# Encoder layer with windowed attention, bidirectional RWKV mixing and output projection

A Trainium2 kernel in Tile, and a series of changes to it. Each change is traced through the code, then its result is given.

The kernel records its instructions in a `Plan`, which derives dependencies from the buffers that each operation reads and writes, simulates the five engines with a cost model, and issues the operations in the resulting order under `manual_schedule`. Three phases follow one another: the projections of the attention branch, then attention together with the RWKV inputs of group 0, then a loop over `steps` that runs the two directions of the RWKV recurrence in eight chunks per step while later steps are prepared. Both branches leave their results in the DRAM tiles `mixd`, where each of the five blocks has four token tiles with eight slots of 128 channels. The output projection multiplies each slot by a block of `wo` in a split of high and low parts. Tiles 0 to 15 get seven slots into `part` during the loop and the eighth slot in a closing pass, and tiles 16 to 19 are finished in one go.

## The inputs

The reference program's inputs, by name, type and shape:

~~~text
x_prompt: float32 [1, 2048, 1024]
x_sample: float32 [1, 512, 1024]
norm_g: float32 [1, 1024]
w_in: float32 [1, 1024, 4224]
shift_mu: float32 [1, 2176]
w0: float32 [1, 2, 512]
w_up: float32 [1, 2, 64, 512]
a0: float32 [1, 2, 512]
a_up: float32 [1, 2, 64, 512]
k_k: float32 [1, 512]
k_a: float32 [1, 512]
r_k: float32 [1, 8, 64]
lnx_g: float32 [1, 512]
lnx_b: float32 [1, 512]
q_norm_g: float32 [1, 64]
k_norm_g: float32 [1, 64]
rpb: float32 [1, 8, 15, 31]
w_out: float32 [1, 1024, 1024]
~~~

## The kernel

This version passes the check below. Parts that the changes do not touch are left out, as marked.

~~~python
import numpy as np
import concourse.bass as bass
import concourse.bass_isa as bass_isa
import concourse.tile as tile
from concourse import mybir
F32 = mybir.dt.float32
F32R = mybir.dt.float32r
F16 = mybir.dt.float16
I32 = mybir.dt.int32
AF = mybir.ActivationFunctionType
ALU = mybir.AluOpType
AX = mybir.AxisListType
PSUM = bass.MemoryType.PSUM
DRAM = bass.MemoryType.DRAM
NTOK = 2560
NTILE = 20
HALF_C = 0.5 * float(np.exp(-0.5))
LN_2_14 = float(14.0 * np.log(2.0))
NEG = -1.0e30
IN_NAMES = [
    "x", "wr", "wa", "wo", "ng", "mu", "up", "w0", "a0", "kk", "ka", "rk", "lg", "lb", "gq", "gk",
    "b_top", "b_mid", "b_bot", "b_smp", "ident", "mask", "sgn", "smask", "blk",
]
def tile_order():
    t = np.arange(NTOK).reshape(5, 8, 4, 16).transpose(0, 2, 1, 3)
    return t.reshape(-1)
def score_masks():
    s = np.arange(64)[:, None]
    t = np.arange(64)[None, :]
    before = (s < t).astype(np.float32)
    upto = {0: (s <= t).astype(np.float32), 1: ((63 - s) >= t).astype(np.float32)}
    out = np.zeros((2, 128, 128), np.float32)
    for d in range(2):
        out[d, :64, :64] = before
        out[d, :64, 64:] = -upto[d]
        out[d, 64:, :64] = before
        out[d, 64:, 64:] = upto[d]
    return np.ascontiguousarray(out.transpose(1, 0, 2))
# ... lines 39 to 60 left out
def layouts(inp):
# ... lines 62 to 73 left out
    res = {
# ... lines 75 to 81 left out
        "gq": np.tile(a["q_norm_g"][0], 2)[:, None], "gk": np.tile(a["k_norm_g"][0], 2)[:, None],
# ... lines 83 to 85 left out
        "smask": np.tile(np.concatenate([np.zeros(1), np.ones(64)]).astype(np.float32), (128, 8)),
# ... lines 87 to 91 left out
    def __init__(self, buf, steps, arr, dt):
        self.buf, self.steps, self.arr, self.dt = buf, steps, arr, dt
    @property
    def shape(self):
        return self.arr.shape
    def __getitem__(self, idx):
        return Ref(self.buf, self.steps + (lambda a: a[idx],), self.arr[idx], self.dt)
    def first_partition(self):
        return (self.arr.ctypes.data - self.buf.arr.ctypes.data) // self.buf.arr.strides[0]
    def rearrange(self, pat, **sizes):
        return Ref(self.buf, self.steps + (lambda a: a.rearrange(pat, **sizes),), view_rearrange(self.arr, pat, sizes),
                   self.dt)
    def to_broadcast(self, shape):
        shape = list(shape)
        return Ref(self.buf, self.steps + (lambda a: a.to_broadcast(shape),), np.broadcast_to(self.arr, shape), self.dt)
    def bitcast(self, dt):
        return Ref(self.buf, self.steps + (lambda a: a.bitcast(dt),), self.arr, dt)
    def real(self):
        a = self.buf.real()[:]
        for f in self.steps:
            a = f(a)
        return a
# ... lines 114 to 141 left out
    def __init__(self, make, shape, dt, psum, prior):
        super().__init__(self, (), np.empty(shape, np.dtype("V%d" % mybir.dt.size(dt))), dt)
        self.make, self.psum, self.prior, self.tile = make, psum, prior, None
        self.wrote, self.read, self.before, self.closed = [], [], [], False
    def real(self):
        if self.tile is None:
            self.tile = self.make()
        return self.tile
class Plan:
    ENGINES = ("tensor", "vector", "scalar", "gpsimd", "sync")
    NOTICE = {"tensor": {"tensor": 0.0, "vector": 0.2, "scalar": 0.2, "gpsimd": 0.2, "sync": 0.19},
# ... lines 153 to 156 left out
    def __init__(self, tc):
        self.tc, self.ops, self.boost = tc, [], 0
    def pool(self, bufs=1, **kw):
        return PlanPool(self, self.tc.alloc_tile_pool(bufs=bufs, **kw), kw.get("space") == PSUM, bufs)
    def engine(self, name):
        return PlanEngine(self, name)
    def add(self, eng, call, args, kw):
        out = kw["out"] if "out" in kw else args[0]
        writes = [a for a in (out, kw.get("accum_out")) if isinstance(a, Ref)]
# ... lines 166 to 168 left out
        for r in reads:
            op.deps.update(q for q, arr in r.buf.wrote if not q.done and (r.buf.psum or overlap(arr, r.arr)))
        for r in writes:
            b = r.buf
            op.deps.update(q for q, arr in b.wrote + b.read if not q.done and (b.psum or overlap(arr, r.arr)))
        for refs, wr in ((reads, False), (writes, True)):
            for r in refs:
                b = r.buf
                if b.closed:
                    raise RuntimeError("a tile is used after its slot went to another one")
                if b.prior is not None:
                    b.before = [q for q, _ in b.prior.wrote + b.prior.read]
                    b.prior.closed, b.prior = True, None
                if wr and b.psum:
                    op.deps.update(q for q in b.before if not q.done)
                    b.wrote, b.read = [(op, r.arr)], []
                elif wr:
                    op.deps.update(q for q in b.before if not q.done)
                    b.wrote = [u for u in b.wrote if not same(u[1], r.arr)] + [(op, r.arr)]
                    b.read = [u for u in b.read if not same(u[1], r.arr)]
                else:
                    b.read.append((op, r.arr))
        op.deps.discard(op)
        self.ops.append(op)
        return op
    @staticmethod
    def cost(eng, call, out, reads, kw):
        n = int(np.prod(out.shape[1:]))
        psum = any(r.buf.psum for r in reads)
        if eng == "tensor":
            if call == "transpose" or reads[0].dt != F32:
                return max(n * (2 if call == "transpose" else 1), 60) / 2400.0 + 0.0025
            return max(4 * n, 60) / 2400.0 + 0.005
        if eng == "sync":
            return 0.46
        pointers = sum(1 for r in reads if int(np.prod(r.shape[1:])) == 1)
        if eng == "scalar":
            return 0.053 + n * 0.00083 + (0.0 if psum else 0.042) + 0.093 * pointers
        if eng == "gpsimd":
            if call == "partition_all_reduce":
                return 0.38
            return 0.14 + n * 0.00212 if call == "tensor_tensor" else 0.07 + n * 0.001
        if call == "reciprocal":
            return 0.06 + n * 0.0065
        n = max([n] + [int(np.prod(r.shape[1:])) for r in reads])
        two = call not in ("tensor_copy", "tensor_scalar", "memset")
        return (0.068 + n * (0.00104 if two or psum else 0.00052) + (0.061 if n > 1 else 0) * pointers)
    def run(self):
        import heapq
        ops = self.ops
        for op in ops:
            op.left = 0
            for q in op.deps:
                if not q.done:
                    op.left += 1
                    q.users.append(op)
        clock = dict.fromkeys(self.ENGINES, 0.0)
        future = {e: [] for e in self.ENGINES}
        ready = {e: [] for e in self.ENGINES}
        ready["full"] = []
        array = ArrayClock()
        dma = 0.0
        def release(op):
            t = max([0.0] + [q.end + self.NOTICE[q.eng][op.eng] for q in op.deps if q.end is not None])
            heapq.heappush(future[op.eng], (t, op.prio, op.n, op))
        for op in ops:
            if op.left == 0:
                release(op)
        left = len(ops)
        order = []
        while left:
            best = None
            for e in self.ENGINES:
                while future[e] and future[e][0][0] <= clock[e]:
                    t, p, n, op = heapq.heappop(future[e])
                    heapq.heappush(ready["full" if e == "tensor" and op.full() else e], (p, n, op))
                some = ready[e] or e == "tensor" and ready["full"]
                start = clock[e] if some else future[e][0][0] if future[e] else None
                if start is not None and (best is None or start < best[0]):
                    best = (start, e)
            if best is None:
                raise RuntimeError("the plan's buffers wait for each other")
            start, e = best
            queue = ready[e]
            if e == "tensor" and ready["full"] and (not queue or ready["full"][0] < queue[0] or array.wants_full(start)):
                queue = ready["full"]
            if not queue:
                clock[e] = start
                continue
            op = heapq.heappop(queue)[2]
            op.start = start
            clock[e] = op.end = start + (array.run(start, op) if e == "tensor" else op.cost)
            if e == "sync":
                dma = max(dma, op.end + 0.65) + op.bytes() / 3.6e5
                op.end = dma + 0.95
            op.done = True
            order.append(op)
            left -= 1
            for u in op.users:
                u.left -= 1
                if u.left == 0:
                    release(u)
        with self.tc.manual_schedule():
            for op in order:
                op.issue(self.tc.nc)
        for op in ops:
            op.end = None
            op.deps, op.users = (), []
        self.ops = []
        return max(clock.values())
class ArrayClock:
    WINDOW = 4096 / 1200.0
    def __init__(self):
        self.fast, self.window, self.work = False, 0, {}
    def advance(self, start):
        w = int(start / self.WINDOW)
        while self.window < w:
            busy = self.work.pop(self.window, 0.0) / self.WINDOW
            self.fast = busy >= (0.41 if self.fast else 0.77)
            self.window += 1
    def wants_full(self, start):
        self.advance(start)
        if not self.fast:
            return True
        left = (self.window + 1) * self.WINDOW - start
        return self.work.get(self.window, 0.0) + 0.45 * left < 0.43 * self.WINDOW
    def run(self, start, op):
        self.advance(start)
        if op.args[0].first_partition():
            return 0.055
        cost, rows = op.cost * (1 if self.fast else 2), op.args[1].shape[0]
        x, end = start, start + cost
        while x < end:
            w = int(x / self.WINDOW + 1e-9)
            y = min(end, (w + 1) * self.WINDOW)
            self.work[w] = self.work.get(w, 0.0) + (y - x) * rows / 128.0
            x = y if y > x else end
        return cost
def same(a, b):
    return a.shape == b.shape and a.strides == b.strides and a.ctypes.data == b.ctypes.data
def overlap(a, b):
    try:
        return np.shares_memory(a, b, max_work=300)
    except np.exceptions.TooHardError:
        return True
class Op:
    __slots__ = ("n", "eng", "call", "args", "kw", "cost", "prio", "deps", "users", "left", "start", "end",
                 "done")
    def __init__(self, n, eng, call, args, kw, cost, prio):
        self.n, self.eng, self.call, self.args, self.kw, self.cost, self.prio = n, eng, call, args, kw, cost, prio
        self.deps, self.users, self.left, self.end, self.done = set(), [], 0, None, False
    def full(self):
        return self.args[1].shape[0] == 128 and not self.args[0].first_partition()
    def bytes(self):
        return next(a.arr.nbytes for a in self.args if isinstance(a, Ref))
    def issue(self, nc):
        real = lambda a: a.real() if isinstance(a, Ref) else a
        getattr(getattr(nc, self.eng), self.call)(*[real(a) for a in self.args],
                                                  **{k: real(v) for k, v in self.kw.items()})
class PlanEngine:
    def __init__(self, plan, name):
        self.plan, self.name = plan, name
    def __getattr__(self, call):
        return lambda *args, **kw: self.plan.add(self.name, call, args, kw)
class PlanPool:
    def __init__(self, plan, pool, psum, bufs):
        self.plan, self.pool, self.psum, self.bufs, self.turns = plan, pool, psum, bufs, {}
    def tile(self, shape, dt, name, tag=None, bufs=None):
        tag, bufs = tag or name, bufs or self.bufs
        turn = self.turns.setdefault(tag, [])
        b = Buf(lambda: self.pool.tile(shape, dt, tag=tag, name=name, bufs=bufs), shape, dt, self.psum,
                turn[-bufs] if len(turn) >= bufs else None)
        turn.append(b)
        return b
    def release(self):
        self.pool.release()
def encoder_layer(tc, x, wr, wa, wo, ng, mu, up, w0, a0, kk, ka, rk, lg, lb, gq, gk,
                  b_top, b_mid, b_bot, b_smp, ident, mask, sgn, smask, blk, y):
    plan = Plan(tc)
    T, V, S, G, D = (plan.engine(e) for e in Plan.ENGINES)
    biases = [b_top, b_mid, b_mid, b_bot, b_smp]
    cst = plan.pool(name="cst", bufs=1)
    dr = plan.pool(name="dr", bufs=1, space=DRAM)
    ps = plan.pool(name="ps", bufs=2, space=PSUM)
    def bank(tag, n=512):
        return ps.tile([128, n], F32, tag=tag, name=tag)
    def const(src, shape, name):
        t = cst.tile(shape, F32, name=name)
        D.dma_start(t, src)
        return t
# ... lines 359 to 361 left out
    ang = cst.tile([128, 8], F32, name="ang")
    V.scalar_tensor_tensor(out=ang, in0=ngt, scalar=-1.0, in1=ngt, op0=ALU.mult, op1=ALU.max)
    hmu = cst.tile([128, 17], F32, name="hmu")
    omu = cst.tile([128, 17], F32, name="omu")
    V.tensor_scalar(out=hmu, in0=mut, scalar1=0.5, scalar2=None, op0=ALU.mult)
    V.tensor_scalar(out=omu, in0=mut, scalar1=-1.0, scalar2=1.0, op0=ALU.mult, op1=ALU.add)
    def dram(shape, name, dt=F32):
        return dr.tile(shape, dt, name=name)
# ... lines 370 to 377 left out
    xd = [dram([2, 128, 8, 512], f"xd{b}", F16) for b in range(5)]
    mixd = [dram([4, 128, 8, 128], f"mix{b}") for b in range(5)]
    part = [dram([128, 1024], f"part{i}") for i in range(16)]
    def rsqrt(pool, v, n, tag):
        r = pool.tile([128, n], F32, tag="rsr" + tag, name="rsq_r")
        t = pool.tile([128, n], F32, tag="rst" + tag, name="rsq_t")
        V.tensor_scalar(out=r[:].bitcast(I32), in0=v[:].bitcast(I32), scalar1=1, scalar2=-1,
                        op0=ALU.logical_shift_right, op1=ALU.bitwise_xor)
        V.tensor_scalar(out=r[:].bitcast(I32), in0=r[:].bitcast(I32), scalar1=0x5F3759E0, scalar2=None, op0=ALU.add)
        for _ in range(4):
            V.tensor_tensor(out=t, in0=r, in1=r, op=ALU.mult)
            V.tensor_tensor(out=t, in0=t, in1=v, op=ALU.mult)
            V.tensor_scalar(out=t, in0=t, scalar1=-0.5, scalar2=1.5, op0=ALU.mult, op1=ALU.add)
            V.tensor_tensor(out=r, in0=r, in1=t, op=ALU.mult)
        return r
    def natural(ap):
        return ap.rearrange("p (r t c) -> p t r c", t=4, c=16)
    def tiled(ap):
        return ap.rearrange("p (t r c) -> p t r c", t=4, c=16)
    def wprep(pool, src, n, tag, stage=2, keep=2):
        w = pool.tile([128, 8, n], F32, tag=tag + "w", name="w_" + tag, bufs=stage)
        D.dma_start(w, src)
        am = pool.tile([128, 8], F32, tag=tag + "am", name="am")
        V.tensor_reduce(out=am, in_=w, op=ALU.max, axis=AX.X, apply_absolute_value=True)
        V.tensor_tensor(out=am, in0=am, in1=ang, op=ALU.mult)
        m1 = pool.tile([128, 4], F32, tag=tag + "m", name="m1", bufs=keep + 1)
# ... lines 404 to 407 left out
        gs = pool.tile([128, 8], F32, tag=tag + "gs", name="gs")
# ... lines 409 to 411 left out
        hi = pool.tile([128, 8, n], F16, tag=tag + "h", name="hi_" + tag, bufs=keep)
        lo = pool.tile([128, 8, n], F16, tag=tag + "l", name="lo_" + tag, bufs=keep)
# ... lines 414 to 417 left out
    xh = [xpool.tile([128, 8, 512], F16, name=f"xh{b}") for b in range(5)]
    xl = [xpool.tile([128, 8, 512], F16, name=f"xl{b}") for b in range(5)]
    apool = plan.pool(name="apool", bufs=1)
    kT = apool.tile([128, 4, NTOK], F32, name="kT")
    vsc = apool.tile([128, 2], F32, name="vsc")
    p1 = plan.pool(name="p1", bufs=2)
    if True:
        gqt = p1.tile([128, 1], F32, name="gqt", bufs=1)
        gkt = p1.tile([128, 1], F32, name="gkt", bufs=1)
        D.dma_start(gqt, gq)
        D.dma_start(gkt, gk)
        gq8 = p1.tile([128, 1], F32, name="gq8", bufs=1)
        V.tensor_scalar(out=gq8, in0=gqt, scalar1=0.125, scalar2=None, op0=ALU.mult)
        for b in range(5):
            xt = [None] * 4
            ss = p1.tile([128, 4], F32, tag="ss", name="ss")
            for j in range(4):
                xt[j] = p1.tile([128, 1024], F32, tag="xt", name="xt", bufs=4)
                D.dma_start(xt[j], x[4 * b + j])
                jk = p1.tile([128, 1024], F32, tag="jk", name="jk", bufs=1)
# ... lines 438 to 451 left out
        for gi, kind, e in [(g, kd, e) for g, kd in ((1, "k"), (2, "v"), (0, "q"), (3, "g")) for e in range(2)]:
# ... lines 453 to 455 left out
            if kind == "g":
                hs = p1.tile([128, 1], F32, tag="hs", name="hs")
                V.tensor_scalar(out=hs, in0=m1[:, 3:4], scalar1=0.5, scalar2=None, op0=ALU.mult)
            ec = slice(256 * e, 256 * e + 256)
            for b in range(5):
                if kind in "kq":
                    z = p1.tile([128, 4, 256], F32, tag="z", name="z", bufs=2)
                    ss = p1.tile([128, 16], F32, tag="ssq", name="ssq")
                for j in range(4):
# ... lines 465 to 470 left out
                    if kind in "kq":
                        S.activation(out=z[:, j], in_=pa, func=AF.Copy, scale=m1[:, 3:4])
                        sq = p1.tile([128, 256], F32, tag="sq", name="sq")
# ... lines 474 to 476 left out
                    elif kind == "v":
                        vt = p1.tile([128, 256], F32, tag="gz", name="vt", bufs=3)
                        S.activation(out=vt, in_=pa, func=AF.Copy, scale=2.0 ** -19)
                        dst = vad[b * 512:(b + 1) * 512, ec].rearrange("(r t c) e -> t r c e", t=4, c=16)
                        D.dma_start(dst[j], vt)
                    else:
                        gz = p1.tile([128, 256], F32, tag="gz", name="gz", bufs=3)
                        th = p1.tile([128, 256], F32, tag="sq", name="gth")
# ... lines 485 to 488 left out
                if kind in "kq":
# ... lines 490 to 493 left out
                    for p in range(2):
# ... lines 495 to 497 left out
                        if kind == "q":
                            qt = p1.tile([128, 512], F32, tag="qt", name="qt")
                            S.activation(out=qt, in_=pt, func=AF.Copy, scale=gq8)
                            D.dma_start(qtd[b][2 * e + p], qt)
                        else:
                            S.activation(out=natural(kT[:, 2 * e + p, b * 512:(b + 1) * 512]), in_=tiled(pt[:]),
                                         func=AF.Copy, scale=gkt)
    plan.run()
    p1.release()
    kkt = cst.tile([128, 4], F32, name="kkt")
    D.dma_start(kkt, kk)
    bkt = cst.tile([128, 128], F32, name="bkt")
    D.dma_start(bkt, blk)
    pool_keep = [5]
    def rwkv_weights(pool, gi):
        hi, lo, m1 = wprep(pool, wr[gi], 128, "wr", 1, pool_keep[0])
        return {"gi": gi, "p": (gi - 1) // 4, "part": "krvg"[(gi - 1) % 4] if gi else "l", "hi": hi, "lo": lo, "m1": m1}
    def rwkv_block(pool, take, W, b, xhb, xlb):
        pa = take()
        n = 0
        for wt, xx in (("lo", xhb), ("hi", xlb), ("hi", xhb)):
            for k in range(8):
                T.matmul(pa, W[wt][:, k], xx[k], start=n == 0, stop=n == 23)
                n += 1
        ub = pool.tile([128, 514], F32, tag="ub", name="ub", bufs=6)
        S.activation(out=natural(ub[:, 1:513]), in_=tiled(pa[:]), func=AF.Copy, scale=W["m1"][:, 3:4])
        last = W.pop("last", None)
        if last is None:
            G.memset(ub[:, 0:1], 0.0)
        else:
            G.tensor_copy(ub[:, 0:1], last[:, 512:513])
            G.tensor_copy(last[:, 513:514], ub[:, 1:2])
            shifted(pool, take, W, b - 1, last)
        if b < 3:
            W["last"] = ub
        else:
            G.memset(ub[:, 513:514], 0.0)
            shifted(pool, take, W, b, ub)
    def shifted(pool, take, W, b, ub):
        gi, p, part = W["gi"], W["p"], W["part"]
        temp = lambda shape, name: pool.tile(shape, F32, tag="sm", name=name, bufs=4)
        sm = temp([128, 512], "sm")
# ... lines 540 to 542 left out
        V.scalar_tensor_tensor(out=z, in0=sm, scalar=hmu[:, gi:gi + 1], in1=z, op0=ALU.mult, op1=ALU.add)
        if part == "l":
            S.activation(out=z[0:64], in_=z[0:64], func=AF.Tanh)
            D.dma_start(zl[b], z)
        elif part == "k":
# ... lines 548 to 552 left out
            s2 = pool.tile([2, 2, 512], F32, tag="ssq2", name="s2", bufs=1)
            for d in range(2):
                dst = s2[:, d].rearrange("p (c s) -> p c s", s=64)
                V.tensor_copy(dst[:, :, ::-1] if d else dst, pq[0:2].rearrange("p (c s) -> p c s", s=64))
                D.dma_start(ssd[p][b][d].rearrange("c h t -> h c t"), dst)
        elif part == "r":
            D.dma_start(zrk[p][b][0], z)
        elif part == "v":
            D.dma_start(zvg[p][b][0], z)
            for d in range(2):
# ... lines 563 to 568 left out
                for j in range(4):
                    T.transpose(pt[:, j * 128:(j + 1) * 128], z[:, j * 128:(j + 1) * 128], idt)
                vt = temp([128, 4, 128], "vt2")
                S.copy(out=vt[:].rearrange("p j d -> p (j d)"), in_=pt)
                D.dma_start(vtok[p][b][d].rearrange("(j s) d -> s j d", s=128), vt)
        else:
            th = temp([128, 512], "gth2")
            S.activation(out=th, in_=z, func=AF.Tanh, scale=0.5)
            V.scalar_tensor_tensor(out=z, in0=th, scalar=1.0, in1=z, op0=ALU.add, op1=ALU.mult)
            D.dma_start(zvg[p][b][1], z)
    p2 = plan.pool(name="p2", bufs=2)
    p3 = plan.pool(name="p3", bufs=2)
    def attention():
        for ct in range(4):
            w0c = (0, 8, 24, 32)[ct]
            vb = {}
            def vblock(g):
                if g not in vb:
                    st = p3.tile([128, 512], F32, tag="vst", name="vst", bufs=1)
                    src = vad[g * 256:(g + 1) * 256].rearrange("(r c) e -> r c e", c=64)
                    D.dma_start(st, src[:, w0c:w0c + 32])
                    h = p3.tile([128, 512], F16, tag="vh", name="vh", bufs=5)
                    l = p3.tile([128, 512], F16, tag="vl", name="vl", bufs=5)
                    S.copy(out=h, in_=st)
                    G.tensor_tensor(out=l, in0=st, in1=h, op=ALU.subtract)
                    vb[g] = (h, l)
                return vb[g]
            for rb in range(5):
                g0, ng_ = ((0, 3), (1, 4), (3, 4), (5, 3), (8, 2))[rb]
                nk = ng_ * 128
                blocks = [vblock(g0 + i) for i in range(ng_)]
                qt = p3.tile([128, 4, 128], F32, tag="qt", name="aqt")
                for p in range(4):
                    D.dma_start(qt[:, p], qtd[rb][p][:, ct * 128:(ct + 1) * 128])
                sg = p3.tile([128, 512], F32, tag="sg", name="asg", bufs=1)
                D.dma_start(sg, sgd[rb][ct])
                po = bank("o")
                sums = p3.tile([128, 8], F32, tag="sums", name="sums")
                for h in range(8):
# ... lines 608 to 611 left out
                    bt = p3.tile([128, 512], F32, tag="bt", name="bt", bufs=3)
                    D.dma_start(bt[:, 0:nk], biases[rb][ct, h])
                    m = p3.tile([128, 2], F32, tag="m", name="m", bufs=4)
                    V.tensor_tensor_reduce(out=bt[:, 0:nk], in0=sc[:, 0:nk], in1=bt[:, 0:nk], scale=1.0, scalar=-3e38,
# ... lines 616 to 618 left out
                    pe = p3.tile([128, 512], F32, tag="pe", name="pe")
# ... lines 620 to 624 left out
                    ph = p3.tile([128, 512], F16, tag="ph", name="ph")
                    pl = p3.tile([128, 512], F16, tag="pl", name="pl")
# ... lines 627 to 640 left out
                o = p3.tile([128, 512], F32, tag="o", name="ao")
# ... lines 642 to 644 left out
                G.tensor_tensor(out=o, in0=o, in1=sg, op=ALU.mult)
                pt = bank("tr")
                for i in range(4):
                    T.transpose(pt[:, i * 128:(i + 1) * 128], o[:, i * 128:(i + 1) * 128], idt)
                mx = p3.tile([128, 4, 128], F32, tag="o", name="amx")
                S.copy(out=mx[:].rearrange("p i q -> p (i q)"), in_=pt)
                D.dma_start(mixd[rb][ct][:, 3:7], mx)
    attention()
    Ws = [rwkv_weights(p2, gi) for gi in range(5)]
    for b in (4, 0, 1, 2, 3):
        for W in Ws:
            rwkv_block(p2, lambda: bank("acc"), W, b, [xh[b][:, k] for k in range(8)],
                       [xl[b][:, k] for k in range(8)])
    plan.run()
    p3.release()
    p2.release()
    apool.release()
    xpool.release()
    ps.release()
    ps3 = plan.pool(name="ps3", bufs=2, space=PSUM)
    c3 = plan.pool(name="c3", bufs=1)
    NJ, NAK, RK, NY = 4, 1, 2, 3
    p4 = plan.pool(name="p4", bufs=2)
    def bank3(tag="acc"):
        return ps3.tile([128, 512], F32, tag=tag, name="b_" + tag, bufs={"z": 2, "u": 2, "acc": 2, "inv": 1, "in": 1}[tag])
    def const3(src, shape, name):
        t = c3.tile(shape, F32, name=name)
        D.dma_start(t, src)
        return t
# ... lines 674 to 684 left out
    oka = c3.tile([128, 4], F32, name="oka")
    V.tensor_scalar(out=oka, in0=kat, scalar1=-1.0, scalar2=1.0, op0=ALU.mult, op1=ALU.add)
    rkb = c3.tile([128, 4, 128], F32, name="rkb")
# ... lines 688 to 690 left out
    for i in range(2):
        t = c3.tile([128, 8, 65], F32, name=f"s2_{i}")
# ... lines 693 to 695 left out
    for d in range(2):
        for i in range(3):
            t = c3.tile([128, 128], F32, name=f"st{d}_{i}")
# ... lines 699 to 711 left out
    def prep(p, d, b):
        J = {"p": p, "d": d, "b": b, "first": b in ((0, 4), (3, 4))[d]}
        rt = p4.tile([128, 8, 64], F32, tag="rt", name="rt", bufs=RK)
        kt = p4.tile([128, 8, 64], F32, tag="kt", name="kt", bufs=RK)
        upt = p4.tile([128, 128], F32, tag="upt", name="upt")
        D.dma_start(upt, up[:, d, p * 128:(p + 1) * 128])
        lw = p4.tile([128, 512], F32, tag="lw", name="lw", bufs=1)
# ... lines 719 to 729 left out
        tha = p4.tile([128, 8, 64], F32, tag="tha", name="tha", bufs=1)
        S.activation(out=tha, in_=chunks(pb[:]), func=AF.Tanh, scale=0.5, bias=a0t[:, i:i + 1])
        V.tensor_scalar(out=s2[:, :, 1:65], in0=s2[:, :, 1:65], scalar1=1.0, scalar2=None, op0=ALU.add)
        Em = p4.tile([128, 8, 65], F32, tag="Em", name="Em", bufs=1)
        flat = Em[:].rearrange("p c s -> p (c s)")
        V.tensor_tensor_scan(flat, smt, s2[:].rearrange("p c s -> p (c s)"), 0.0, ALU.mult, ALU.add)
        E = p4.tile([128, 8, 65], F32, tag="E", name="E", bufs=1)
        S.activation(out=E[:].rearrange("p c s -> p (c s)"), in_=flat, func=AF.Exp, scale=HALF_C)
        S.activation(out=flat, in_=flat, func=AF.Exp, scale=-HALF_C)
        J["g"] = gt = p4.tile([128, 8], F32, tag="gt", name="gt", bufs=6)
        G.tensor_copy(gt, Em[:, :, 64])
        J["QR"] = QR = p4.tile([128, 8, 2, 64], F32, tag="QR", name="QR", bufs=NJ)
        AK = p4.tile([128, 8, 2, 64], F32, tag="AK", name="AK", bufs=NAK)
        K = AK[:, :, 1, ::-1] if d else AK[:, :, 1]
# ... lines 744 to 759 left out
        J["SC"] = SC = p4.tile([128, 8, 2, 128], F32, tag="SC", name="SC", bufs=NJ)
# ... lines 761 to 770 left out
        J["AT"] = AT = p4.tile([128, 8, 128], F32, tag="AT", name="AT", bufs=NJ)
# ... lines 772 to 777 left out
    def inverse(jobs):
        p = jobs[0]["p"]
        ad = dr.tile([64, 1024], F32, tag="ad", name="ad", bufs=2)
# ... lines 781 to 786 left out
        mt = p4.tile([64, 32, 32], F32, tag="mt", name="mt", bufs=1)
        D.dma_start(mt[:].rearrange("p s t -> p (s t)"), ad)
        rs = p4.tile([64, 32], F32, tag="rs", name="rs")
# ... lines 790 to 793 left out
        nrs = p4.tile([64, 32], F32, tag="nrs", name="nrs")
        V.tensor_scalar(out=nrs, in0=rs, scalar1=-1.0, scalar2=None, op0=ALU.mult)
        X = p4.tile([64, 32, 32], F32, tag="X", name="X", bufs=1)
        tmp = p4.tile([64, 256], F32, tag="tmp", name="tmp", bufs=1)
# ... lines 798 to 808 left out
        td = dr.tile([2, 64, 1024], F32, tag="td", name="td", bufs=2)
        D.dma_start(td[0], X[:].rearrange("p s t -> p (s t)"))
        D.dma_start(td[1], mt[:].rearrange("p s t -> p (s t)"))
        for d, J in enumerate(jobs):
            SC = J["SC"]
            SU = units(SC[:])
# ... lines 815 to 818 left out
            t11 = p4.tile([32, 16, 32], F32, tag="t11", name="t11", bufs=1)
            D.dma_start(t11, t_[0])
            bs = p4.tile([64, 16, 32], F32, tag="bs", name="bs", bufs=1)
# ... lines 822 to 829 left out
            J["UV"] = UV = p4.tile([128, 8, 128], F32, tag="UV", name="UV", bufs=4)
            D.dma_start(UV[64:128], vtok[p][J["b"]][d].rearrange("(c s) d -> s c d", s=64))
    def next_state(d):
        turn[d] = (turn[d] + 1) % 3
        return sts[d][turn[d]]
    def chain_chunk(J, c, yt):
# ... lines 836 to 845 left out
        pz, pu = bank3("z"), bank3("u")
        if S0 is not None:
            T.matmul(pz[:, 0:128], QR[:, c].rearrange("p a s -> p (a s)"), S0, start=True, stop=False)
        for h in range(2):
            l0 = 64 * h
            T.matmul(pz[0:64, l0:l0 + 64], SC[64:128, c, h, 0:64], UV[64:128, c, l0:l0 + 64],
                     start=S0 is None, stop=S0 is None or h == 1)
        zs = p4.tile([64, 128], F32, tag=f"zs{d}", name="zs")
        S.copy(out=zs, in_=pz[0:64, 0:128])
# ... lines 855 to 861 left out
        S1 = next_state(d)
        scale = not (d == 1 and last_of_job)
        for l, q in halves:
            src = pu[l, 128:192]
# ... lines 866 to 870 left out
            elif scale:
                junk = p4.tile([128, 1], F32, tag="junk", name="junk", bufs=4)
# ... lines 873 to 877 left out
        for h in range(2):
            l0 = 64 * h
            T.matmul(pz[64:128, l0:l0 + 64], SC[:, c, h, 64:128], UV[:, c, l0:l0 + 64],
                     start=S0 is None, stop=S0 is None or h == 1)
        r0, y0 = 64 * (c % 2), (c // 2) * 128
        S.copy(out=yt[r0:r0 + 64, y0:y0 + 128], in_=pz[64:128, 0:128])
    def finish_job(J, t):
        p, b = J["p"], J["b"]
        if (p, b) not in ydone:
            ydone.add((p, b))
            D.dma_start(yd[p][b], t)
            return
        y1 = p4.tile([128, 512], F32, tag="fy", name="fy", bufs=1)
# ... lines 891 to 893 left out
        mean = p4.tile([128, 8], F32, tag="mean", name="mean")
# ... lines 895 to 899 left out
        var = p4.tile([128, 8], F32, tag="var", name="var")
# ... lines 901 to 904 left out
        vt = p4.tile([128, 512], F32, tag="fv", name="fv", bufs=1)
        gt = p4.tile([128, 512], F32, tag="fg", name="fg", bufs=1)
        D.dma_start(vt, zvg[p][b][0])
        D.dma_start(gt, zvg[p][b][1])
        pb = bank3("inv")
        rd = p4.tile([128, 2, 512], F32, tag="rd", name="rd", bufs=1)
        D.dma_start(rd, bd[p][b].rearrange("d p s -> p d s"))
        V.tensor_tensor(out=rd[:, 0], in0=rd[:, 0], in1=rd[:, 1], op=ALU.add)
        T.matmul(pb, rkb[:, p], rd[:, 0], start=True, stop=True)
        V.tensor_tensor(out=vt, in0=pb, in1=vt, op=ALU.mult)
        pt = bank3("inv")
        for j in range(4):
            T.transpose(pt[:, j * 128:(j + 1) * 128], t[:, j * 128:(j + 1) * 128], idt)
        yn = sq
        S.activation(out=yn, in_=pt, func=AF.Identity, scale=lgt[:, p:p + 1], bias=lbt[:, p:p + 1])
        G.tensor_tensor(out=yn, in0=yn, in1=vt, op=ALU.add)
        G.tensor_tensor(out=tiled(vt[:]), in0=natural(yn[:]), in1=natural(gt[:]), op=ALU.mult)
        D.dma_start(mixd[b][:, :, 7 if p == 3 else p].rearrange("j c t -> c j t"), vt[:].rearrange("c (j t) -> c j t", t=128))
    N = len(steps)
    J = {}
    def do_prep(n):
        if n < N:
            p, bs = steps[n]
            J[n] = [prep(p, d, bs[d]) for d in range(2)]
    def do_inverse(n):
        if n < N:
            inverse(J[n])
# ... lines 932 to 934 left out
    def feed(n):
        if n >= len(feeds):
            return
        p, b = feeds[n]
        if p not in Wp:
            Wp[p] = [rwkv_weights(p4, 1 + 4 * p + j) for j in range(4)]
        xx = []
        for i in range(2):
            for k in (0, 4):
                t = p4.tile([128, 4, 512], F16, tag="xx", name="xx", bufs=4)
# ... lines 945 to 948 left out
                       [xx[2 + k // 4][:, k % 4] for k in range(8)])
    def out_weights(ks, e):
        slots = [("wrh", 4)] * 4 + [("wrl", 4)] * 4 + [("ub", 6)] * 6
        ws = {}
        for k in ks:
            w = p4.tile([128, 512], F32, tag="sm", name="wst", bufs=4)
            D.dma_start(w, wo[:, (0, 1, 2, 4, 5, 6, 7, 3)[k], e * 512:(e + 1) * 512])
            if k == 7 and len(ks) > 1:
                both = p4.tile([128, 2, 512], F32R, tag="wrw", name="wo3", bufs=1)
                hi, lo = both[:, 0], both[:, 1]
            else:
                hi, lo = (p4.tile([128, 512], F32R, tag=t, name="wo_" + t, bufs=n)[:]
                          for t, n in (slots.pop(0), slots.pop(0)))
            S.copy(out=hi, in_=w)
            V.tensor_tensor(out=lo, in0=w, in1=hi.bitcast(F32), op=ALU.subtract)
            ws[k] = (hi, lo)
        return ws
    def out_tile(i, ks, ws, src, dst):
        k0, k1 = min(ks), max(ks) + 1
        m, mh, ml = (p4.tile([128, 8, 128], t, tag="xx", name=nm, bufs=4)[:, k0:k1]
                     for t, nm in ((F32, "mm"), (F32R, "mh"), (F32R, "ml")))
        D.dma_start(m, mixd[i // 4][i % 4][:, k0:k1])
        S.copy(out=mh, in_=m)
        V.tensor_tensor(out=ml, in0=m, in1=mh.bitcast(F32), op=ALU.subtract)
        for e, w in ws.items():
            ec = slice(e * 512, e * 512 + 512)
            xt = p4.tile([128, 512], F32, tag="sm", name="xr", bufs=4)
            D.dma_start(xt, src[:, ec])
            pa = bank3("in")
            n = 0
            for a_, w_ in ((ml, 0), (mh, 1), (mh, 0)):
                for k in ks:
                    T.matmul(pa, a_[:, k - k0], w[k][w_], start=n == 0, stop=n == 3 * len(ks) - 1)
                    n += 1
            V.tensor_tensor(out=xt, in0=pa, in1=xt, op=ALU.add)
            D.dma_start(dst[:, ec], xt)
    units = [(e, i) for e in range(2) for i in ([*range(16), 16, 17, 18, 19] if e == 0 else [16, 17, 18, 19, *range(16)])]
    ow = {}
    def out_ahead(count):
        for _ in range(count):
            if not units:
                return
            e, i = units.pop(0)
            if e not in ow:
                ow[e] = out_weights(list(range(8)), e)
            if i < 16:
                out_tile(i, list(range(7)), {e: ow[e]}, x[i], part[i])
            else:
                out_tile(i, list(range(8)), {e: ow[e]}, x[i], y[i])
    do_prep(0)
    do_inverse(0)
    feed(0)
    do_prep(1)
    for n in range(N):
        plan.boost = 3000
        ys = [p4.tile([128, 512], F32, tag="yt", name="yt", bufs=NY) for _ in range(2)]
        for c in range(8):
            chain_chunk(J[n][0], c, ys[0])
            chain_chunk(J[n][1], 7 - c, ys[1])
        plan.boost = 0
        for d in range(2):
            finish_job(J[n][d], ys[d])
        do_inverse(n + 1)
        do_prep(n + 2)
        feed(n + 1)
        if n >= 14:
            out_ahead(7)
    out_ahead(len(units))
    last = {0: out_weights([7], 0), 1: ow[1]}
    for b in (1, 2, 0, 3):
        for i in range(4 * b, 4 * b + 4):
            out_tile(i, [7], last, part[i], y[i])
    plan.run()
    p4.release()
    c3.release()
    ps3.release()
    for pool in (dr, cst):
        pool.release()
def kernel(**inputs):
# ... lines 1028 to 1030 left out
    nc = bacc.Bacc("TRN2", target_bir_lowering=False, num_devices=1)
    arrays, args = {}, []
    for name in IN_NAMES:
        arrays[f"in_{name}_dram"] = host[name]
        args.append(nc.dram_tensor(f"in_{name}_dram", host[name].shape, mybir.dt.from_np(host[name].dtype),
                                   kind="ExternalInput").ap())
    args.append(nc.dram_tensor("out_0_dram", (NTILE, 128, 1024), F32, kind="ExternalOutput").ap())
    with tile.TileContext(nc) as tc:
        encoder_layer(tc, *args)
    r = run_bass_kernel_spmd(nc, [arrays], core_ids=[0])
    got = np.asarray(r.results[0]["out_0_dram"]).reshape(NTOK, 1024)
# ... lines 1042 to 1045 left out
~~~

## The check

Each version is built for the chip and then run in the instruction-level simulator with its race detector on. The run must end, and the outputs must be finite and agree with the reference within bounds. A version can fail by a data race (a PSUM bank conflict among them), a semaphore race, a deadlock, NaN or inf, wrong values, a read of memory that it has not written, or a refusal by the build. The simulator fills memory that was never written with NaN and refuses most reads of bytes that still belong to an earlier tile. Tile gives a tile its slot at its first write; tiles of one tag take their slots in the order in which the code first writes them, while other ready work may be reordered; a deadlock over slots is found when the kernel is built.

## Change 1, to the kernel above

~~~diff
--- before.py
+++ after.py
@@ -312,7 +312,7 @@
     except np.exceptions.TooHardError:
         return True
 class Op:
-    __slots__ = ("n", "eng", "call", "args", "kw", "cost", "prio", "deps", "users", "left", "start", "end",
+    __slots__ = ("gid", "n", "eng", "call", "args", "kw", "cost", "prio", "deps", "users", "left", "start", "end",
                  "done")
     def __init__(self, n, eng, call, args, kw, cost, prio):
         self.n, self.eng, self.call, self.args, self.kw, self.cost, self.prio = n, eng, call, args, kw, cost, prio
@@ -502,7 +502,7 @@
                         else:
                             S.activation(out=natural(kT[:, 2 * e + p, b * 512:(b + 1) * 512]), in_=tiled(pt[:]),
                                          func=AF.Copy, scale=gkt)
-    plan.run()
+    print("phase 1", plan.run())
     p1.release()
     kkt = cst.tile([128, 4], F32, name="kkt")
     D.dma_start(kkt, kk)
@@ -648,14 +648,14 @@
                     T.transpose(pt[:, i * 128:(i + 1) * 128], o[:, i * 128:(i + 1) * 128], idt)
                 mx = p3.tile([128, 4, 128], F32, tag="o", name="amx")
                 S.copy(out=mx[:].rearrange("p i q -> p (i q)"), in_=pt)
-                D.dma_start(mixd[rb][ct][:, 3:7], mx)
+                D.dma_start(mixd[rb][ct][:, 4:8], mx)
     attention()
     Ws = [rwkv_weights(p2, gi) for gi in range(5)]
     for b in (4, 0, 1, 2, 3):
         for W in Ws:
             rwkv_block(p2, lambda: bank("acc"), W, b, [xh[b][:, k] for k in range(8)],
                        [xl[b][:, k] for k in range(8)])
-    plan.run()
+    print("phase 2", plan.run())
     p3.release()
     p2.release()
     apool.release()
@@ -919,7 +919,7 @@
         S.activation(out=yn, in_=pt, func=AF.Identity, scale=lgt[:, p:p + 1], bias=lbt[:, p:p + 1])
         G.tensor_tensor(out=yn, in0=yn, in1=vt, op=ALU.add)
         G.tensor_tensor(out=tiled(vt[:]), in0=natural(yn[:]), in1=natural(gt[:]), op=ALU.mult)
-        D.dma_start(mixd[b][:, :, 7 if p == 3 else p].rearrange("j c t -> c j t"), vt[:].rearrange("c (j t) -> c j t", t=128))
+        D.dma_start(mixd[b][:, :, p].rearrange("j c t -> c j t"), vt[:].rearrange("c (j t) -> c j t", t=128))
     N = len(steps)
     J = {}
     def do_prep(n):
@@ -952,8 +952,8 @@
         ws = {}
         for k in ks:
             w = p4.tile([128, 512], F32, tag="sm", name="wst", bufs=4)
-            D.dma_start(w, wo[:, (0, 1, 2, 4, 5, 6, 7, 3)[k], e * 512:(e + 1) * 512])
-            if k == 7 and len(ks) > 1:
+            D.dma_start(w, wo[:, k, e * 512:(e + 1) * 512])
+            if k == 3 and len(ks) > 1:
                 both = p4.tile([128, 2, 512], F32R, tag="wrw", name="wo3", bufs=1)
                 hi, lo = both[:, 0], both[:, 1]
             else:
@@ -990,9 +990,9 @@
                 return
             e, i = units.pop(0)
             if e not in ow:
-                ow[e] = out_weights(list(range(8)), e)
+                ow[e] = out_weights([0, 1, 2, 4, 5, 6, 7, 3], e)
             if i < 16:
-                out_tile(i, list(range(7)), {e: ow[e]}, x[i], part[i])
+                out_tile(i, [0, 1, 2, 4, 5, 6, 7], {e: ow[e]}, x[i], part[i])
             else:
                 out_tile(i, list(range(8)), {e: ow[e]}, x[i], y[i])
     do_prep(0)
@@ -1014,11 +1014,11 @@
         if n >= 14:
             out_ahead(7)
     out_ahead(len(units))
-    last = {0: out_weights([7], 0), 1: ow[1]}
+    last = {0: out_weights([3], 0), 1: ow[1]}
     for b in (1, 2, 0, 3):
         for i in range(4 * b, 4 * b + 4):
-            out_tile(i, [7], last, part[i], y[i])
-    plan.run()
+            out_tile(i, [3], last, part[i], y[i])
+    print("phase 3", plan.run())
     p4.release()
     c3.release()
     ps3.release()
~~~

The change moves attention's output to slots 4 to 7 of `mixd` and the RWKV output to slot `p`, has `out_weights` read `wo` in natural order, defers block 3, and adds a `gid` slot and prints. Two things are to be checked: whether every `mixd` slice loaded by `out_tile` has been written by then, and whether each `mixd` slot meets its own block of `wo`.

`finish_job` stores slot `p` of `mixd[b]` only on the second visit of `(p, b)`. By `J["first"]`, direction 0 starts at block 0 and direction 1 at block 3, so a group needs at least four steps before both directions have covered block 0. One step holds one `p`, so four groups need at least sixteen. The first `out_ahead(7)` comes at `n == 14`, after fifteen. Its first call has `ks` of `[0, 1, 2, 4, 5, 6, 7]`, and `k0, k1 = min(ks), max(ks) + 1` gives 0 and 8. The load therefore takes all eight slots of `mixd[0][0]`. The kernel above already reads groups 0 to 2 here, so slot 3 is the unwritten one, and `Plan.add` makes its later store wait for this load.

Attention in slots 4 to 7 meets `wo` blocks 4 to 7, and group 3 in slot 3 meets block 3, so the pairing holds.

The matmuls run `for k in ks` and skip column 3, so a chip would lose nothing. In the simulator the load still reads a 128 by 128 slice of NaN.

Verdict: it produces NaN or inf.

Result: the version produced NaN or inf.

~~~text
NonfiniteError: mix0_6648 has 16384 nan elements, 12.5%
~~~

## Change 2, to the kernel above

This one passes the check and is taken as given; some later changes start from it.

~~~diff
--- before.py
+++ after.py
@@ -312,7 +312,7 @@
     except np.exceptions.TooHardError:
         return True
 class Op:
-    __slots__ = ("n", "eng", "call", "args", "kw", "cost", "prio", "deps", "users", "left", "start", "end",
+    __slots__ = ("gid", "n", "eng", "call", "args", "kw", "cost", "prio", "deps", "users", "left", "start", "end",
                  "done")
     def __init__(self, n, eng, call, args, kw, cost, prio):
         self.n, self.eng, self.call, self.args, self.kw, self.cost, self.prio = n, eng, call, args, kw, cost, prio
@@ -502,7 +502,7 @@
                         else:
                             S.activation(out=natural(kT[:, 2 * e + p, b * 512:(b + 1) * 512]), in_=tiled(pt[:]),
                                          func=AF.Copy, scale=gkt)
-    plan.run()
+    print("phase 1", plan.run())
     p1.release()
     kkt = cst.tile([128, 4], F32, name="kkt")
     D.dma_start(kkt, kk)
@@ -655,7 +655,7 @@
         for W in Ws:
             rwkv_block(p2, lambda: bank("acc"), W, b, [xh[b][:, k] for k in range(8)],
                        [xl[b][:, k] for k in range(8)])
-    plan.run()
+    print("phase 2", plan.run())
     p3.release()
     p2.release()
     apool.release()
@@ -663,7 +663,7 @@
     ps.release()
     ps3 = plan.pool(name="ps3", bufs=2, space=PSUM)
     c3 = plan.pool(name="c3", bufs=1)
-    NJ, NAK, RK, NY = 4, 1, 2, 3
+    NJ, NAK, RK, NY = 4, 1, 1, 3
     p4 = plan.pool(name="p4", bufs=2)
     def bank3(tag="acc"):
         return ps3.tile([128, 512], F32, tag=tag, name="b_" + tag, bufs={"z": 2, "u": 2, "acc": 2, "inv": 1, "in": 1}[tag])
@@ -1018,7 +1018,7 @@
     for b in (1, 2, 0, 3):
         for i in range(4 * b, 4 * b + 4):
             out_tile(i, [7], last, part[i], y[i])
-    plan.run()
+    print("phase 3", plan.run())
     p4.release()
     c3.release()
     ps3.release()
~~~

## Change 3, to the kernel above

~~~diff
--- before.py
+++ after.py
@@ -241,21 +241,17 @@
             for e in self.ENGINES:
                 while future[e] and future[e][0][0] <= clock[e]:
                     t, p, n, op = heapq.heappop(future[e])
-                    heapq.heappush(ready["full" if e == "tensor" and op.full() else e], (p, n, op))
-                some = ready[e] or e == "tensor" and ready["full"]
-                start = clock[e] if some else future[e][0][0] if future[e] else None
+                    heapq.heappush(ready[e], (p, n, op))
+                start = clock[e] if ready[e] else future[e][0][0] if future[e] else None
                 if start is not None and (best is None or start < best[0]):
                     best = (start, e)
             if best is None:
                 raise RuntimeError("the plan's buffers wait for each other")
             start, e = best
-            queue = ready[e]
-            if e == "tensor" and ready["full"] and (not queue or ready["full"][0] < queue[0] or array.wants_full(start)):
-                queue = ready["full"]
-            if not queue:
+            if not ready[e]:
                 clock[e] = start
                 continue
-            op = heapq.heappop(queue)[2]
+            op = heapq.heappop(ready[e])[2]
             op.start = start
             clock[e] = op.end = start + (array.run(start, op) if e == "tensor" else op.cost)
             if e == "sync":
~~~

The change removes the separate `ready["full"]` queue, so that tensor operations are taken from `ready["tensor"]` by priority alone, without `array.wants_full`. Two things are to be checked: whether the dependencies in `Plan.add` keep matmuls on one PSUM tile in program order, and whether tiles of one tag from `bank` and `bank3` can take their slots in the new issue order without a deadlock.

For a PSUM buffer a read in `Plan.add` depends on all of `r.buf.wrote`, and a write on all of `b.wrote + b.read`, whichever columns they touch. Each write then sets `b.wrote, b.read = [(op, r.arr)], []`, so the writers of one tile form a chain in program order. `run` hands an operation to `release` only when its `left` is 0, so priority picks among operations whose chain is complete. A tile of 512 F32 columns is one 2 KiB bank, and the Trainium skill (PSUM) states that a group's first matmul clears flags in its own bank only. Groups in different tiles may interleave, and order within a tile holds.

A tile's `prior` is `turn[-bufs]`, and its first write waits for `b.before`, that prior tile's last write and the reads after it. Each tag thus has `bufs` chains, two for "z" and one for "inv", and never more live tiles than slots. Every dependency names an operation added earlier, so the waits close no circle, and some operation is ready until `left` reaches 0.

Verdict: it passes the check.

Result: the version passed the check.

## Change 4, on top of change 2

~~~diff
--- before.py
+++ after.py
@@ -663,7 +663,7 @@
     ps.release()
     ps3 = plan.pool(name="ps3", bufs=2, space=PSUM)
     c3 = plan.pool(name="c3", bufs=1)
-    NJ, NAK, RK, NY = 4, 1, 1, 3
+    NJ, NAK, RK, NY = 4, 1, 2, 3
     p4 = plan.pool(name="p4", bufs=2)
     def bank3(tag="acc"):
         return ps3.tile([128, 512], F32, tag=tag, name="b_" + tag, bufs={"z": 2, "u": 2, "acc": 2, "inv": 1, "in": 1}[tag])
@@ -919,7 +919,7 @@
         S.activation(out=yn, in_=pt, func=AF.Identity, scale=lgt[:, p:p + 1], bias=lbt[:, p:p + 1])
         G.tensor_tensor(out=yn, in0=yn, in1=vt, op=ALU.add)
         G.tensor_tensor(out=tiled(vt[:]), in0=natural(yn[:]), in1=natural(gt[:]), op=ALU.mult)
-        D.dma_start(mixd[b][:, :, 7 if p == 3 else p].rearrange("j c t -> c j t"), vt[:].rearrange("c (j t) -> c j t", t=128))
+        D.dma_start(mixd[b][:, :, p].rearrange("j c t -> c j t"), vt[:].rearrange("c (j t) -> c j t", t=128))
     N = len(steps)
     J = {}
     def do_prep(n):
~~~

The change raises `RK` from 1 to 2 and has `finish_job` write its result to slot `p` of `mixd` for every `p`, where `p == 3` went to slot 7. Two things are to be checked: whether `finish_job` and `attention` write disjoint slots of `mixd`, and whether every slot that `out_tile` loads has been written and matches the `wo` block paired with it.

`attention` stores `mixd[rb][ct][:, 3:7]`, slots 3 to 6, and the phase 2 `plan.run()` issues those stores before phase 3 is planned. `finish_job` now stores slot `p`, and `rkb[:, p]` has four groups, so group 3 goes to slot 3. The sets meet there: the later RWKV store replaces attention's slice, which `out_weights` pairs with `wo` block 4.

The rewritten line was the one that filled slot 7, so the two stores now cover slots 0 to 6. Units below 16 use `list(range(7))`, hence `k1` is 7 and their loads stay inside. Two calls of `out_ahead(7)` take tiles 0 to 13. The third, at `n == 16`, takes 14, 15 and then 16 with `list(range(8))`, so its load spans slots 0 to 7 of `mixd[4][0]`.

Slot 7 there is unwritten, and the load reads a 128 by 128 slice of NaN. This is met before the closing pass, whose "xx" tiles come later in code order. The clash in slot 3 gives only finite wrong sums, which show when outputs are compared.

Verdict: it produces NaN or inf.

Result: the version produced NaN or inf.

~~~text
NonfiniteError: mix4_7859 has 16384 nan elements, 12.5%
~~~

## Change 5, on top of change 2

~~~diff
--- before.py
+++ after.py
@@ -663,7 +663,7 @@
     ps.release()
     ps3 = plan.pool(name="ps3", bufs=2, space=PSUM)
     c3 = plan.pool(name="c3", bufs=1)
-    NJ, NAK, RK, NY = 4, 1, 1, 3
+    NJ, NAK, RK, NY = 4, 1, 2, 3
     p4 = plan.pool(name="p4", bufs=2)
     def bank3(tag="acc"):
         return ps3.tile([128, 512], F32, tag=tag, name="b_" + tag, bufs={"z": 2, "u": 2, "acc": 2, "inv": 1, "in": 1}[tag])
@@ -952,8 +952,8 @@
         ws = {}
         for k in ks:
             w = p4.tile([128, 512], F32, tag="sm", name="wst", bufs=4)
-            D.dma_start(w, wo[:, (0, 1, 2, 4, 5, 6, 7, 3)[k], e * 512:(e + 1) * 512])
-            if k == 7 and len(ks) > 1:
+            D.dma_start(w, wo[:, k, e * 512:(e + 1) * 512])
+            if k == 3 and len(ks) > 1:
                 both = p4.tile([128, 2, 512], F32R, tag="wrw", name="wo3", bufs=1)
                 hi, lo = both[:, 0], both[:, 1]
             else:
~~~

The change raises `RK` from 1 to 2, has `out_weights` load block `k` of `wo` without the permutation, and gives the `wo3` tile to `k == 3` in place of `k == 7`. Two things are to be checked: whether block `k` of `wo` matches the contents of `mixd` slot `k`, and whether `ow[1][7]` still holds its slots when the last `out_tile` calls read it.

`attention` fills slots 3 to 6 of `mixd`, and `finish_job` fills slots 0 to 2 and, for `p == 3`, slot 7. The version it starts from reads `wo` through `(0, 1, 2, 4, 5, 6, 7, 3)[k]`, so attention's four slots meet blocks 4 to 7 and slot 7 meets block 3. The diff keeps both stores but loads `wo[:, k, ...]`. Slots 3, 4, 5 and 6 now meet blocks 3, 4, 5 and 6, and slot 7 meets block 7. Only slots 0 to 2 keep their own rows, so five of eight products are wrong.

`k == 3` takes "wo3", so in `ow[1]` the seven other indices share the seven pairs of `slots`, and index 7 gets the last pair, two "ub" tiles. After `out_ahead(len(units))`, `out_weights([7], 0)` pops the first pair, two "wrh" tiles, and `out_tile` takes "xx" and "sm". `ow[1][7]` keeps its slots.

Every slot is written and finite, but tiles 0 to 19 all sum mispaired products, so both outputs are wrong.

Verdict: it gives wrong values.

Result: the version gave wrong values.

~~~text
output 0 (1, 2048, 1024): relative error 6.361e-01 (under 2e-2 is asked for); farthest at (0, 1357, 830): -521.1757202148438 for 503.5484619140625
output 1 (1, 512, 1024): relative error 6.543e-01 (under 2e-2 is asked for); farthest at (0, 506, 1005): -339.0911865234375 for 269.6150207519531
~~~

## Change 6, on top of change 2

~~~diff
--- before.py
+++ after.py
@@ -663,7 +663,7 @@
     ps.release()
     ps3 = plan.pool(name="ps3", bufs=2, space=PSUM)
     c3 = plan.pool(name="c3", bufs=1)
-    NJ, NAK, RK, NY = 4, 1, 1, 3
+    NJ, NAK, RK, NY = 4, 1, 2, 3
     p4 = plan.pool(name="p4", bufs=2)
     def bank3(tag="acc"):
         return ps3.tile([128, 512], F32, tag=tag, name="b_" + tag, bufs={"z": 2, "u": 2, "acc": 2, "inv": 1, "in": 1}[tag])
@@ -1014,10 +1014,10 @@
         if n >= 14:
             out_ahead(7)
     out_ahead(len(units))
-    last = {0: out_weights([7], 0), 1: ow[1]}
+    last = {0: out_weights([3], 0), 1: ow[1]}
     for b in (1, 2, 0, 3):
         for i in range(4 * b, 4 * b + 4):
-            out_tile(i, [7], last, part[i], y[i])
+            out_tile(i, [3], last, part[i], y[i])
     print("phase 3", plan.run())
     p4.release()
     c3.release()
~~~

The change raises `RK` from 1 to 2 and makes the closing pass load weights and run `out_tile` for index 3 in place of 7. Two things are to be checked: whether `part` and the closing pass together add each of the eight blocks exactly once, and whether `ow[1][3]` still holds its slots when the closing `out_tile` calls read it.

For `i < 16`, `out_ahead` calls `out_tile(i, list(range(7)), ..., x[i], part[i])`, so `part[i]` holds `x[i]` plus slots 0 to 6, for both values of `e`. The closing call now has `ks` of `[3]`: `k0` is 3, `k1` is 4, and slot 3 is loaded and added to `part[i]`. Slot 3 is attention's first slice, already in the sum, while slot 7, where `finish_job` puts `p == 3`, is added nowhere for these tiles. One block counts twice and one is missing.

In `ow[1]`, index 7 takes "wo3" and index 3 the fourth pair of `slots`, two "wrl" tiles. `out_weights([3], 0)` pops the first pair, two "wrh" tiles, and displaces those of `ow[1][0]`. `ow[1][3]` therefore keeps its slots, and both halves multiply slot 3 by `wo` block 4, the right partner.

The closing loop covers tiles 0 to 15, and all of them end with a wrong sum. Tiles 16 to 19 went to `y` with `list(range(8))` and stay correct.

Verdict: it gives wrong values.

Result: the version gave wrong values.

~~~text
output 0 (1, 2048, 1024): relative error 4.354e-01 (under 2e-2 is asked for); farthest at (0, 1357, 190): 60.55149841308594 for -480.08056640625
output 1 (1, 512, 1024): relative error 1.704e-06 (under 2e-2 is asked for); farthest at (0, 449, 260): 479.3608703613281 for 479.3623962402344
~~~
